# A change to a kernel

A Trainium2 kernel in raw Bass. Each change is traced through the code before it is run; then its result is given, and at the end why.

## The inputs

From the reference program:

~~~python
D_MODEL = 1024
BATCH = 1
SEQ = 256
DEPTH = 4
N_MIXERS = 3
SB_HEADS = 16
SB_HEAD_DIM = D_MODEL // SB_HEADS
SB_BLOCK = 128
SSD_EXPAND = 2
SSD_D_INNER = SSD_EXPAND * D_MODEL
SSD_HEAD_DIM = 64
SSD_HEADS = SSD_D_INNER // SSD_HEAD_DIM
SSD_GROUPS = 8
SSD_HPG = SSD_HEADS // SSD_GROUPS
SSD_STATE = 128
SSD_CONV = 4
SSD_CHUNK = 128
SSD_CONV_DIM = SSD_D_INNER + 2 * SSD_GROUPS * SSD_STATE
SSD_IN_DIM = SSD_D_INNER + SSD_CONV_DIM + SSD_HEADS
SSD_NORM_GROUP = SSD_D_INNER // SSD_GROUPS
SC_WIDTH = 3
D_FF = 2816
RMS_EPS = 1e-6
N_SB_LAYERS = (DEPTH + 2) // 3
N_SSD_LAYERS = (DEPTH + 1) // 3
N_SC_LAYERS = DEPTH // 3
kernel_name = "hybrid_sb_ssd_shortconv_macaron"
_drawn_inputs = setup_inputs
def setup_inputs(seed: int = 0) -> dict:
    key = jax.random.key(seed)
    ks = jax.random.split(key, 24)
    f32 = jnp.float32
    def wn(k, shape, fan_in):
        return jax.random.normal(k, shape, f32) * (fan_in ** -0.5)
    def gain(k, shape):
        return 1.0 + 0.01 * jax.random.normal(k, shape, f32)
    dt0 = jnp.exp(jax.random.uniform(ks[14], (N_SSD_LAYERS, SSD_HEADS), f32)
                  * (np.log(0.1) - np.log(0.001)) + np.log(0.001))
    dt_bias = dt0 + jnp.log(-jnp.expm1(-dt0))
    return {
        "x": jax.random.normal(ks[0], (BATCH, SEQ, D_MODEL), f32),
        "ffn1_norm": gain(ks[1], (DEPTH, D_MODEL)),
        "ffn1_w_gu": wn(ks[2], (DEPTH, D_MODEL, 2 * D_FF), D_MODEL),
        "ffn1_w_down": wn(ks[3], (DEPTH, D_FF, D_MODEL), D_FF),
        "mix_norm": gain(ks[4], (DEPTH, D_MODEL)),
        "ffn2_norm": gain(ks[5], (DEPTH, D_MODEL)),
        "ffn2_w_gu": wn(ks[6], (DEPTH, D_MODEL, 2 * D_FF), D_MODEL),
        "ffn2_w_down": wn(ks[7], (DEPTH, D_FF, D_MODEL), D_FF),
        "sb_w_qkv": wn(ks[8], (N_SB_LAYERS, D_MODEL, 3 * D_MODEL), D_MODEL),
        "sb_w_o": wn(ks[9], (N_SB_LAYERS, D_MODEL, D_MODEL), D_MODEL),
        "ssd_w_in": wn(ks[10], (N_SSD_LAYERS, D_MODEL, SSD_IN_DIM), D_MODEL),
        "ssd_conv_w": wn(ks[11], (N_SSD_LAYERS, SSD_CONV, SSD_CONV_DIM), SSD_CONV),
        "ssd_conv_b": 0.01 * jax.random.normal(ks[12], (N_SSD_LAYERS, SSD_CONV_DIM), f32),
        "ssd_dt_bias": dt_bias,
        "ssd_a_log": jnp.log(jax.random.uniform(ks[15], (N_SSD_LAYERS, SSD_HEADS), f32, 1.0, 16.0)),
        "ssd_d": gain(ks[16], (N_SSD_LAYERS, SSD_HEADS)),
        "ssd_norm": gain(ks[17], (N_SSD_LAYERS, SSD_D_INNER)),
        "ssd_w_out": wn(ks[18], (N_SSD_LAYERS, SSD_D_INNER, D_MODEL), SSD_D_INNER),
        "sc_w_in": wn(ks[19], (N_SC_LAYERS, D_MODEL, 3 * D_MODEL), D_MODEL),
        "sc_conv_w": wn(ks[20], (N_SC_LAYERS, SC_WIDTH, D_MODEL), SC_WIDTH),
        "sc_w_out": wn(ks[21], (N_SC_LAYERS, D_MODEL, D_MODEL), D_MODEL),
        "final_norm": gain(ks[22], (D_MODEL,)),
    }
def setup_inputs(seed=0):
    import zlib
    import numpy as np
    out = dict(_drawn_inputs(seed))
    spreads = {}
    factors = {'ffn1_norm': 5.483,
     'mix_norm': 2.973,
     'ffn2_norm': 7.427,
     'ssd_conv_b': 26.811,
     'ssd_d': 64.0,
     'ssd_norm': 56.256,
     'final_norm': 31.819}
    for name, (base, spread) in spreads.items():
        noise = np.random.default_rng([zlib.crc32(name.encode()), seed]).standard_normal(out[name].shape)
        drawn = base * np.exp(spread * noise) if base else spread * noise
        out[name] = __import__('jax').numpy.asarray(drawn.astype(out[name].dtype))
    for name, factor in factors.items():
        out[name] = (out[name] * factor).astype(out[name].dtype)
    return out
~~~

## The kernel

This version passes the check below. Parts that the changes do not touch are left out, as marked.

~~~python
from contextlib import ExitStack
import concourse.bass as bass
from concourse import mybir
F32 = mybir.dt.float32
F32R = mybir.dt.float32r
ACT = mybir.ActivationFunctionType
ALU = mybir.AluOpType
P = 128
SEQ, D, DFF = 256, 1024, 2816
HALVES = SEQ // P
KD = D // P
NB = D // 512
QUARTERS = NB * HALVES
EPS = 1e-6
HEADS, HEAD_DIM = 16, 64
HEADS_PER_J = 4
SSD_IN, SSD_INNER, SSD_G, SSD_HPG, SSD_P, SSD_N = 6176, 2048, 8, 4, 64, 128
SSD_HEADS = SSD_G * SSD_HPG
# ... lines 19 to 22 left out
BLOCK = 2048
SPLIT_SLOTS = 3
STAGE_SLOTS = 6
SSD_STAGE_SLOTS = 3
# ... lines 27 to 34 left out
    for u, kind in enumerate(UNITS):
# ... lines 36 to 56 left out
N_UNITS, N_SUMS = len(UNITS), UNITS.count("S")
HOME = {"A1": "B11", "A2": "B11", "A3": "B12", "A4": "B21"}
# ... lines 59 to 66 stand in the diff
          ("ffn", 3, 0), ("attention", 3, 1), ("ffn", 3, 1)]
BLOCKS = {"ffn": len(FFN_ORDER), "attention": 4 + 8 + 4, "ssd": 1 + 8 + 16 + 8, "conv": 16 + 4}
def build_trunk(nc, x, ffn1_norm, ffn1_w_gu, ffn1_w_down, mix_norm, ffn2_norm, ffn2_w_gu,
# ... lines 70 to 72 left out
    base, total = [], 0
    for kind, _, _ in PHASES:
# ... lines 75 to 77 left out
    n_phases = len(PHASES)
    def nth(kind, p):
        return sum(1 for k, _, _ in PHASES[:p] if k == kind)
    def before(p, **per_phase):
        return sum(per_phase.get(k, 0) for k, _, _ in PHASES[:p])
    def rows_before(p):
        return before(p, attention=1, ssd=1, conv=1)
    def raw_base(p):
        return before(p, ssd=3 * SSD_G, conv=2 * KD)
    def chan_base(p):
        return before(p, ssd=4 * SSD_G, conv=KD)
    def tap_base(p):
        return before(p, ssd=3 * 4 * SSD_G, conv=SC_W * KD)
# ... lines 91 to 93 left out
        return before(p, conv=KD)
    def mt_base(p):
        return before(p, attention=KD, ssd=SSD_G, conv=KD)
    def mtp_base(p):
        return before(p, attention=KD, ssd=SSD_G)
# ... lines 99 to 139 left out
        kh, n = divmod(i - 16, NB)
# ... lines 141 to 143 left out
        kind, i = PHASES[p][0], n - base[p]
# ... lines 145 to 148 left out
        kind, _, index = PHASES[p]
# ... lines 150 to 152 left out
    home, loaded, slot_of, loads = {}, {}, {}, []
# ... lines 154 to 166 left out
    for p, (kind, _, index) in enumerate(PHASES):
# ... lines 168 to 186 left out
    with ctx:
        ctx.enter_context(nc.allow_non_contiguous_dma(reason="parameter rows"))
        def sb(name, shape, dt=F32):
            return ctx.enter_context(nc.sbuf_tensor(name, shape, dt))
        def sem(name):
            return ctx.enter_context(nc.semaphore(name))
        stage = [sb(f"stage{i}", [P, BLOCK]) for i in range(SSD_STAGE_SLOTS)]
        w_hi = [sb(f"w_hi{i}", [P, BLOCK], F32R) for i in range(SPLIT_SLOTS)]
        w_lo = [sb(f"w_lo{i}", [P, BLOCK], F32R) for i in range(SPLIT_SLOTS)]
        x_res = sb("x_res", [P, HALVES, D])
# ... lines 197 to 203 left out
        ident = sb("ident", [P, P])
        ones = sb("ones", [P, P])
# ... lines 206 to 212 stand in the diff
        rstd = sb("rstd", [P, 2])
# ... lines 214 to 216 left out
        neg_half = sb("neg_half", [P, 2])
# ... lines 218 to 230 left out
        xn = area(HALVES * D).rearrange("p (h c) -> p h c", h=HALVES)
# ... lines 232 to 239 left out
        par_rows = area(3 * P).rearrange("p (t c) -> p t c", t=3)
        final_gain = area(D)
# ... lines 242 to 244 left out
        z_soft = area(2 * 384).rearrange("p (b c) -> p b c", b=2)
        softplus = area(2 * 384).rearrange("p (b c) -> p b c", b=2)
        att = area(2 * 384).rearrange("p (b c) -> p b c", b=2)
# ... lines 248 to 271 left out
        dts = sb("dts", [P, 9, CH])
# ... lines 273 to 278 stand in the diff
        dta_lo = sb("dta_lo", [P, CH], F32R)
# ... lines 280 to 286 left out
        bank = [ctx.enter_context(nc.psum_tensor(f"bank{i}", [P, 512], F32)) for i in range(8)]
        up = bank[4:6]
        tb = bank[6:8]
        z_bank = bank[4:7]
# ... lines 291 to 294 left out
        stage_in = [sem(f"stage_in{i}") for i in range(STAGE_SLOTS)]
        hi_done = sem("hi_done")
        lo_done = sem("lo_done")
        block_used = sem("block_used")
        x_in = [sem(f"x_in{n}") for n in range(NB)]
        norms_in = sem("norms_in")
# ... lines 301 to 303 left out
        out_done = sem("out_done")
        const_zero = sem("const_zero")
        const_done = sem("const_done")
        par_ps = sem("par_ps")
        par_sb = sem("par_sb")
        acc_ready = sem("acc_ready")
        x_updated = sem("x_updated")
        sq_done = sem("sq_done")
        rms_step = sem("rms_step")
        rstd_done = sem("rstd_done")
        diag_done = sem("diag_done")
        xs_scaled = sem("xs_scaled")
        xs2_hi_done = sem("xs2_hi_done")
# ... lines 317 to 323 stand in the diff
        xt_lo_done = sem("xt_lo_done")
# ... lines 325 to 348 left out
# ... lines 349 to 355 stand in the diff
# ... lines 356 to 368 left out
        def sum_pair(i):
# ... lines 370 to 381 stand in the diff
                eng.wait_ge(acc_ready, before(p, ffn=3, attention=2, ssd=2, conv=2) + i // 2 + 1)
# ... lines 383 to 402 left out
        def _(sp):
# ... lines 404 to 412 stand in the diff
                sp.dma_start(par_rows[16:48, 2, :], ssd_conv_b.rearrange("l (k c) -> (l k) c", c=P)).then_inc(par_in, 16)
                sp.dma_start(par_rows[48:72, 2, :], sc_conv_w[0].rearrange("w (k c) -> (w k) c", c=P)).then_inc(par_in, 16)
            after_ssd = 1 + max(q for q in range(n_phases) if PHASES[q][0] == "ssd")
            def load(m):
# ... lines 417 to 442 left out
                kh, half = {"G0": (0, 0), "G1": (1, 0), "U0": (0, 1), "U1": (1, 1),
# ... lines 444 to 450 stand in the diff
            load_mixer_vectors()
# ... lines 452 to 462 stand in the diff
            pool.memset(ident[:, :], 0.0).then_inc(const_zero, 1)
            pool.wait_ge(const_zero, 1)
            pool.affine_select(out=ident[:, :], in_=ident[:, :], compare_op=ALU.not_equal, fill=1.0,
                               base=0, pattern=[[-1, P]], channel_multiplier=1).then_inc(const_done, 1)
            pool.memset(neg_half[:, :], -0.5).then_inc(const_zero, 1)
            pool.memset(ones[:, :], 1.0).then_inc(const_zero, 1)
# ... lines 469 to 483 stand in the diff
            pool.dma_start(a_log_bc[:, :], ssd_a_log.to_broadcast([P, SSD_HEADS])).then_inc(bc_in, 16)
            pool.dma_start(d_bc[:, :], ssd_d.to_broadcast([P, SSD_HEADS])).then_inc(bc_in, 16)
            def root(mean, t, result, step_sem, first, done, scale):
# ... lines 487 to 499 stand in the diff
                    return
                if rows_before(p) >= 1:
                    pool.wait_ge(row_ps, rows_before(p))
# ... lines 503 to 513 left out
            def weight_sums(p):
                _, layer, index = PHASES[p]
                w_gu = (ffn1_w_gu, ffn2_w_gu)[index][layer]
                for u in range(N_UNITS):
# ... lines 518 to 522 left out
                    pool.dma_start(stage[other][:, :].rearrange("p (k c) -> p k c", k=4), b22,
                                   accum_op=ALU.add).then_inc(a3_in, 16)
# ... lines 525 to 531 stand in the diff
                if p < n_phases and PHASES[p][0] == "ssd":
# ... lines 533 to 545 left out
                    for g in range(SSD_G):
# ... lines 547 to 550 left out
                        for c in range(2):
                            d = decay[:, c, g, :, :]
# ... lines 553 to 558 stand in the diff
                if n >= total:
                    return
                s, q, c = slot_of[n], n % SPLIT_SLOTS, block_columns(n)
                p = max(r for r in range(n_phases) if base[r] <= n)
                u, name = FFN_ORDER[n - base[p]] if PHASES[p][0] == "ffn" else (0, None)
                sums = sums_before(nth("ffn", p), u)
                if name in SUM_STEP:
                    act.wait_ge(w_summed, len(SUM_STEP) * sums + SUM_STEP[name])
                elif name == "A2":
                    act.wait_ge(a2_in, 16 * (sums + 1))
                elif name == "A3":
                    act.wait_ge(a3_in, 16 * (sums + 1))
                else:
                    act.wait_ge(stage_in[s], loaded[n])
                if n >= SPLIT_SLOTS:
                    act.wait_ge(block_used, n - SPLIT_SLOTS + 1)
                act.activation(w_hi[q][:, 0:c], stage[s][:, 0:c], ACT.Copy).then_inc(hi_done, 1)
            def entry(p):
                kind = PHASES[p][0] if p < n_phases else None
                def square(i):
                    h, n = i % 2, i // 2
# ... lines 580 to 588 stand in the diff
                    act.activation(entry_quarter(p, i)[0],
# ... lines 590 to 607 stand in the diff
                x_hi(3)
            def rstd_row_copy(p):
                act.wait_ge(row_ps, rows_before(p) + 1)
                act.activation(rstd_row[:, :], tb[1][:, 0:SEQ], ACT.Copy).then_inc(row_done, 1)
# ... lines 612 to 670 left out
            def attention(p):
# ... lines 672 to 684 stand in the diff
                            act.wait_ge(block_used, b0 + 2 * n + 2)
                        act.activation(v_sb[:, h, D * n:D * (n + 1)].rearrange("p (q s c) -> p q s c", q=4, s=4)[:, :, 0:4:3, :],
# ... lines 687 to 697 left out
                for j in range(4):
                    split(b0 + 8 + 2 * j)
                    for m in range(HEADS_PER_J):
# ... lines 701 to 707 left out
                        act.activation(z_soft[:, h % 2, :], z_soft[:, h % 2, :], ACT.Exp, scale=-1.0).then_inc(exp_done, 1)
                        act.wait_ge(exp_done, H + 1)
# ... lines 710 to 719 stand in the diff
                attend(HEADS - 1)
                o_hi(7)
                split(b0 + 17)
            def ssd(p):
# ... lines 724 to 743 left out
                def z_copy(n, halves=(0, 1)):
                    for h in halves:
                        if h == 0:
                            act.wait_ge(zz_ps, n + 1)
                        else:
                            act.wait_ge(block_used, b0 + 2 * n + 3)
                        act.activation(z_sb[:, h, 512 * n:512 * (n + 1)], up[h][:, :], ACT.Copy,
                                       scale=rstd[:, h:h + 1]).then_inc(zz_done, 1)
# ... lines 752 to 767 left out
# ... lines 768 to 777 stand in the diff
# ... lines 778 to 838 left out
# ... lines 839 to 851 stand in the diff
                    t = SCTAPS + (SC_W - 1) * KD + j
                    act.activation(u_sb[:, b, :], ch[:, b, :], ACT.Copy, scale=par[:, t:t + 1]).then_inc(tap_first, 1)
# ... lines 854 to 856 left out
# ... lines 857 to 865 stand in the diff
            entry(n_phases)
        @block.vector
        def _(dve):
            def split(n):
                if n >= total:
                    return
                s, q, c = slot_of[n], n % SPLIT_SLOTS, block_columns(n)
                dve.wait_ge(hi_done, n + 1)
                dve.tensor_tensor(w_lo[q][:, 0:c], stage[s][:, 0:c], w_hi[q][:, 0:c].bitcast(F32),
                                  ALU.subtract).then_inc(lo_done, 1)
# ... lines 876 to 884 left out
                dve.scalar_tensor_tensor(xq, acc(i)[:, :], half_rstd[:, h:h + 1] if kind == "ffn" else 1.0, xq,
                                         ALU.mult, ALU.add).then_inc(x_updated, 1)
            def entry(p):
                kind = PHASES[p][0] if p < n_phases else None
                def upd(i):
                    if p >= 1:
                        update(p - 1, i)
                def gain(i):
                    n = i // 2
                    dve.wait_ge(xt_ps, QUARTERS * p + i + 1)
                    dve.tensor_tensor(xg[:, i, :].rearrange("p (k t) -> p k t", k=4),
                                      tb[i % 2][:, :].rearrange("p (k t) -> p k t", k=4),
                                      by_column(par[:, gains(p) + 4 * n:gains(p) + 4 * (n + 1)], P),
                                      ALU.mult).then_inc(xg_done, 1)
                def lo(i):
                    dve.wait_ge(xt_hi_done, QUARTERS * p + i + 1)
# ... lines 901 to 914 stand in the diff
                    lo(1)
                    split(base[p] + 1)
                    gain(3)
# ... lines 918 to 932 stand in the diff
                    for h in range(HALVES):
# ... lines 934 to 1025 left out
            def attention(p):
# ... lines 1027 to 1029 left out
                def qk_scale(j, c):
                    if c < 2:
                        dve.wait_ge(qk_ps, 3 * (4 * a + j) + 2)
                    else:
                        dve.wait_ge(block_used, b0 + 4 + 2 * j + 2)
                    qk = bank[c // 2][:, SEQ * (c % 2):SEQ * (c % 2 + 1)]
                    if c < 2:
                        dve.scalar_tensor_tensor(q_t[:, j % 2, c, :], qk, HEAD_DIM ** -0.5,
                                                 rstd_row[:, :], ALU.mult, ALU.mult).then_inc(qk_done, 1)
                        return
                    if j == 0:
                        dve.wait_ge(padded, 3 * a + 1)
                    for e in range(2):
                        r = slice(HEAD_DIM * e, HEAD_DIM * (e + 1))
                        mm = dve.tensor_tensor(k_t[r, j % 2, c % 2, e, :], qk[r, :], rstd_row[r, :], ALU.mult)
# ... lines 1045 to 1056 stand in the diff
                                      mt_hi[:, pair, :].bitcast(F32), ALU.subtract).then_inc(mt_lo_done, 1)
                dve.wait_ge(row_done, rows_before(p) + 1)
# ... lines 1059 to 1093 stand in the diff
            def ssd(p):
# ... lines 1095 to 1257 left out
            dve.wait_ge(par_sb, 1)
# ... lines 1259 to 1267 stand in the diff
        def _(pe):
            PASSES = ((0, 0), (0, 1), (1, 0))
            def parts_of(first):
                return (PASSES[:2], PASSES[2:]) if first else (PASSES,)
            def x_stationary(out_, x_, w, passes, start, stop):
                for a, b in passes:
                    mm = pe.matmul(out_, x_[a], w[b], start=start and (a, b) == (0, 0), stop=stop and (a, b) == (1, 0))
                return mm
# ... lines 1276 to 1280 left out
            def block_in(n):
                pe.wait_ge(lo_done, n + 1)
            def w_pair(n, c0, cols):
                q = n % SPLIT_SLOTS
                return w_hi[q][:, c0:c0 + cols], w_lo[q][:, c0:c0 + cols]
            def x_pair(k, t0=0, tokens=SEQ):
                return xt_hi[:, k, t0:t0 + tokens], xt_lo[:, k, t0:t0 + tokens]
            def transpose_entry(p, i):
                if p >= n_phases:
                    return
                h, n = i % 2, i // 2
                if p == 0:
                    pe.wait_ge(x_in[n], 16)
                else:
                    pe.wait_ge(x_updated, QUARTERS * (p - 1) + i + 1)
                if i >= 2:
                    pe.wait_ge(xg_done, QUARTERS * p + i - 1)
                for k in range(4):
                    xk = x_res[:, h, 512 * n + k * P:512 * n + (k + 1) * P]
                    mm = pe.transpose(tb[i % 2][:, k * P:(k + 1) * P], xk, ident[:, :])
                mm.then_inc(xt_ps, 1)
            def entry_early(p, i):
                if p < n_phases and i >= 1:
# ... lines 1304 to 1316 stand in the diff
                    mm = pe.matmul(tb[1][:, h * P:(h + 1) * P], ones[:, :], rstd_diag[:, h, :], start=True, stop=True)
                mm.then_inc(row_ps, 1)
            def ffn(p):
# ... lines 1320 to 1330 left out
                def up_banks_free(u):
                    if u == 0:
                        pe.wait_ge(xg_done, QUARTERS * (p + 1))
                        if p == 0:
# ... lines 1335 to 1340 stand in the diff
                            if PASSES[0] in passes:
                                pe.wait_ge(xt_hi_done, QUARTERS * p + 2 * kh + h + 1)
# ... lines 1343 to 1367 left out
                    return lambda k: tuple(t[:, k, :] for t in sum_pair(i))
# ... lines 1369 to 1375 stand in the diff
                            mm = x_stationary(acc(i)[:, :], (mt_hi[t], mt_lo[t]), w_pair(n, D * c + 512 * nb, 512), PASSES,
# ... lines 1377 to 1385 left out
                def hidden_transpose(u):
                    pe.wait_ge(gated, 2 * (N_UNITS * f + u + 1))
                    for b in range(down_parts(u)):
                        for c in range(2):
                            for h in range(HALVES):
                                col = P * (2 * b + c)
                                mm = pe.transpose(tb[b][:, c * SEQ + h * P:c * SEQ + (h + 1) * P],
                                                  hid[:, h, col:col + P], ident[:, :])
# ... lines 1394 to 1401 stand in the diff
# ... lines 1402 to 1467 left out
            def attention(p):
                a, b0 = nth("attention", p), base[p]
                for nb in range(NB):
                    for kh in range(2):
                        n = b0 + 2 * nb + kh
# ... lines 1473 to 1484 stand in the diff
                                                      start=kh == 0 and k == 0, stop=kh == 1 and k == 3)
                                if kh == 1 and h == 0 and PASSES[2] in passes:
                                    mm.then_inc(v_ps, 1)
# ... lines 1488 to 1494 stand in the diff
# ... lines 1495 to 1501 left out
                def scores(h):
# ... lines 1503 to 1509 left out
                    elif h == 2:
# ... lines 1511 to 1526 stand in the diff
                                  skip_group_check=True)
# ... lines 1528 to 1720 left out
# ... lines 1721 to 1728 stand in the diff
# ... lines 1729 to 1732 left out
                        for passes in parts_of(j == 0):
                            if passes == PASSES[2:]:
# ... lines 1735 to 1746 stand in the diff
# ... lines 1747 to 1778 left out
~~~

## The check

Each version is built for the chip and then run in the instruction-level simulator with its race detector on. The run must end, and the outputs must be finite and agree with the reference within bounds. A version can fail by a data race, a semaphore race, a deadlock, NaN or inf, wrong values, a read of memory that it has not written, or a refusal by the build. The simulator fills memory that was never written with NaN and refuses most reads of bytes that still belong to an earlier tile.

## Change 1, to the kernel above

~~~diff
--- before.py
+++ after.py
@@ -59,8 +59,8 @@
 LAST_USE = {"B11": "A2", "B12": "A3", "B22": "B22", "B21": "A4"}
 BY_DMA = 1
 SUM_STEP = {"A1": 1, "A4": 2}
-FILLERS = ((0, 1), (2,), (3,), (4,))
-LAST_FILLERS = ((5, 6), (7, 8), (9, 10), (11,))
+FILLERS = ((0, 1), (2, 3), (4,), (5,))
+LAST_FILLERS = ((6, 7), (8, 9), (10,), (11,))
 PHASES = [("ffn", 0, 0), ("attention", 0, 0), ("ffn", 0, 1),
           ("ffn", 1, 0), ("ssd", 1, 0), ("ffn", 1, 1),
           ("ffn", 2, 0), ("conv", 2, 0), ("ffn", 2, 1),
@@ -206,7 +206,6 @@
         upper = sb("upper", [P, P])
         neg_lower = sb("neg_lower", [P, P])
         neg_ones = sb("neg_ones", [P, P])
-        keep = sb("keep", [P, P])
         bar = sb("bar", [P, P])
         ss = sb("ss", [P, QUARTERS])
         ms = sb("ms", [P, 4])
@@ -273,6 +272,8 @@
         acum = sb("acum", [P, CH])
         neg_lower_r = sb("neg_lower_r", [P, P], F32R)
         neg_ones_r = sb("neg_ones_r", [P, P], F32R)
+        ident_r = sb("ident_r", [P, P], F32R)
+        bar_r = sb("bar_r", [P, P], F32R)
         sp_hi, sp_lo = (m[:, KD:KD + 5, :].rearrange("p k t -> p (k t)")[:, 0:3 * 384].rearrange("p (b c) -> p b c", b=3)
                         for m in (mt_hi, mt_lo))
         dta_hi = sb("dta_hi", [P, CH], F32R)
@@ -317,7 +318,8 @@
         xs2_lo_done = sem("xs2_lo_done")
         row_ps = sem("row_ps")
         row_done = sem("row_done")
-        xn_done = sem("xn_done")
+        xn_done, xn_act, xn_gained = sem("xn_done"), sem("xn_act"), sem("xn_gained")
+        first_hi, first_lo = sem("first_hi"), sem("first_lo")
         xt_ps = sem("xt_ps")
         xg_done = sem("xg_done")
         xt_hi_done = sem("xt_hi_done")
@@ -349,7 +351,7 @@
         v_ps, v_done = sem("v_ps"), sem("v_done")
         qk_ps, qk_done = sem("qk_ps"), sem("qk_done")
         z_ps, abs_done, exp_done, ln_done = sem("z_ps"), sem("abs_done"), sem("exp_done"), sem("ln_done")
-        sp_step, sp_masked, sp_hi_done, sp_done = sem("sp_step"), sem("sp_masked"), sem("sp_hi_done"), sem("sp_done")
+        sp_ready, sp_hi_done, sp_done = sem("sp_ready"), sem("sp_hi_done"), sem("sp_done")
         const_rounded = sem("const_rounded")
         padded = sem("padded")
         cum_ps, log_att_done, att_done = sem("cum_ps"), sem("log_att_done"), sem("att_done")
@@ -370,12 +372,14 @@
             return tuple(t[:, 2 * KD - 8 + 2 * i:2 * KD - 6 + 2 * i, :].rearrange("p a t -> p (a t)")
                          .rearrange("p (k t) -> p k t", k=4) for t in (mt_hi, mt_lo))
         gain_of = {("ffn", 0): 0, ("ffn", 1): 2 * 4 * KD}
+        def down_order(p):
+            return (0, 2, 1, 3) if p == n_phases - 1 else (0, 1, 2, 3)
         def acc_wait(eng, p, i):
             kind = PHASES[p][0]
             if i == 3:
                 eng.wait_ge(block_used, base[p + 1])
             elif kind == "ffn":
-                eng.wait_ge(acc_ready, before(p, ffn=3, attention=2, ssd=2, conv=2) + i + 1)
+                eng.wait_ge(acc_ready, before(p, ffn=3, attention=2, ssd=2, conv=2) + down_order(p).index(i) + 1)
             elif i == 1:
                 eng.wait_ge(block_used, base[p + 1] - 1)
             else:
@@ -404,9 +408,6 @@
             def load_x(n):
                 cols = slice(512 * n, 512 * (n + 1))
                 sp.dma_start(x_res[:, :, cols], x[0].rearrange("(h p) c -> p h c", p=P)[:, :, cols]).then_inc(x_in[n], 16)
-            def load_norms():
-                for r0, src in ((0, ffn1_norm), (32, mix_norm), (64, ffn2_norm)):
-                    sp.dma_start(par_rows[r0:r0 + 32, 0, :], src.rearrange("l (k c) -> (l k) c", c=P)).then_inc(norms_in, 16)
             def load_mixer_vectors():
                 sp.dma_start(par_rows[0:N_TAP, 1, :], ssd_conv_w[0].rearrange("w (k c) -> (w k) c", c=P)).then_inc(par_in, 16)
                 sp.dma_start(par_rows[0:16, 2, :], ssd_norm.rearrange("l (k c) -> (l k) c", c=P)).then_inc(par_in, 16)
@@ -444,7 +445,6 @@
                             "B11": (0, 1), "B12": (0, 0), "B21": (1, 1), "B22": (1, 0)}[name]
                 sp.dma_start(to, rows(w_gu[layer], 512 * kh, 4, DFF * half + unit_col(u), 512)).then_inc(done, 16)
             load_x(0)
-            load_norms()
             load(0)
             load_x(1)
             load(1)
@@ -452,11 +452,14 @@
             for m in range(2, len(loads)):
                 load(m)
             sp.dma_start(final_gain, final_norm.rearrange("(a d) -> a d", a=1).to_broadcast([P, D])).then_inc(gain_in, 16)
-            for h in range(HALVES):
-                for n in range(NB):
-                    cols = slice(512 * n, 512 * (n + 1))
-                    sp.wait_ge(xn_done, NB * h + n + 1)
-                    sp.dma_start(out[0, h * P:(h + 1) * P, cols], xn[:, h, cols]).then_inc(out_done, 16)
+            def store(i):
+                h, cols = i % 2, slice(512 * (i // 2), 512 * (i // 2 + 1))
+                sp.dma_start(out[0, h * P:(h + 1) * P, cols], xn[:, h, cols]).then_inc(out_done, 16)
+            for count, i in enumerate((0, 2)):
+                sp.wait_ge(xn_act, count + 1)
+                store(i)
+            sp.wait_ge(xn_done, 1)
+            store(3)
             sp.wait_ge(out_done, 16 * QUARTERS)
         @block.gpsimd
         def _(pool):
@@ -469,15 +472,12 @@
             pool.memset(upper[:, :], 1.0).then_inc(const_zero, 1)
             pool.memset(neg_lower[:, :], -1.0).then_inc(const_zero, 1)
             pool.memset(neg_ones[:, :], -1.0).then_inc(const_zero, 1)
-            pool.memset(keep[:, :], 1.0).then_inc(const_zero, 1)
             pool.memset(bar[:, :], 0.0).then_inc(const_zero, 1)
-            pool.wait_ge(const_zero, 8)
+            pool.wait_ge(const_zero, 7)
             pool.affine_select(out=upper[:, :], in_=upper[:, :], compare_op=ALU.is_ge, fill=0.0,
                                base=0, pattern=[[1, P]], channel_multiplier=-1).then_inc(const_done, 1)
             pool.affine_select(out=neg_lower[:, :], in_=neg_lower[:, :], compare_op=ALU.is_ge, fill=0.0,
                                base=0, pattern=[[-1, P]], channel_multiplier=1).then_inc(const_done, 1)
-            pool.affine_select(out=keep[:, :], in_=keep[:, :], compare_op=ALU.is_gt, fill=0.0,
-                               base=0, pattern=[[1, P]], channel_multiplier=-1).then_inc(const_done, 1)
             pool.affine_select(out=bar[:, :], in_=bar[:, :], compare_op=ALU.is_gt, fill=-1e30,
                                base=0, pattern=[[1, P]], channel_multiplier=-1).then_inc(const_done, 1)
             pool.dma_start(dt_bias_bc[:, :], ssd_dt_bias.to_broadcast([P, SSD_HEADS])).then_inc(bc_in, 16)
@@ -487,13 +487,19 @@
                 pool.tensor_scalar(t[:, 2:4], mean, scale, EPS, ALU.mult, ALU.add).then_inc(step_sem, 1)
                 pool.wait_ge(step_sem, first)
                 pool.tensor_tensor(result, t[:, 2:4], neg_half[:, :], ALU.pow).then_inc(done, 1)
+            def final_rstd():
+                for h in range(HALVES):
+                    pool.wait_ge(sq_done, QUARTERS * n_phases + 2 * (h + 1))
+                    pool.tensor_scalar(ms[:, 2 + h:3 + h], ss[:, 2 + h:3 + h], ss[:, h:h + 1], EPS,
+                                       ALU.add, ALU.add).then_inc(rms_step, 1)
+                    pool.wait_ge(rms_step, 2 * n_phases + h + 1)
+                    pool.tensor_tensor(rstd[:, h:h + 1], ms[:, 2 + h:3 + h], neg_half[:, 0:1],
+                                       ALU.pow).then_inc(rstd_done, 1)
             def phase_rstd(p):
                 pool.wait_ge(sq_done, QUARTERS * (p + 1))
                 pool.tensor_tensor(ms[:, 0:2], ss[:, 0:2], ss[:, 2:4], ALU.add).then_inc(rms_step, 1)
                 pool.wait_ge(rms_step, 2 * p + 1)
                 root(ms[:, 0:2], ms, rstd[:, :], rms_step, 2 * p + 2, rstd_done, 1.0 / D)
-                if p == n_phases:
-                    return
                 pool.wait_ge(rstd_done, p + 1)
                 if PHASES[p][0] == "ffn":
                     pool.tensor_scalar(half_rstd[:, :], rstd[:, :], 0.5, None, ALU.mult).then_inc(half_done, 1)
@@ -525,7 +531,7 @@
                     pool.wait_ge(lo_done, base[p] + FFN_ORDER.index((u, "A1")) + 1)
                     pool.dma_start(stage[to][:, :].rearrange("p (k c) -> p k c", k=4), b22,
                                    accum_op=ALU.add).then_inc(a2_in, 16)
-            for p in range(n_phases + 1):
+            for p in range(n_phases):
                 phase_rstd(p)
                 if p < n_phases and PHASES[p][0] == "ffn":
                     weight_sums(p)
@@ -553,6 +559,7 @@
                             pool.tensor_tensor(d, d, cb[:, c:c + 1, :].to_broadcast([P, SSD_HPG, P]),
                                                ALU.mult).then_inc(wdec_done, 1)
                     y_root(SSD_G - 1)
+            final_rstd()
         @block.scalar
         def _(act):
             def split(n):
@@ -580,9 +587,16 @@
                     if p == 0:
                         act.wait_ge(x_in[n], 16)
                     else:
-                        act.wait_ge(x_updated, QUARTERS * (p - 1) + i + 1)
+                        act.wait_ge(x_updated, QUARTERS * (p - 1) + down_order(p - 1).index(i) + 1)
                     act.activation(squares[:, i, :], x_res[:, h, 512 * n:512 * (n + 1)], ACT.Square,
+                                   scale=1.0 if kind is not None else D ** -0.5,
                                    accum_out=ss[:, i:i + 1]).then_inc(sq_done, 1)
+                def normed(i, count):
+                    h, n = i % 2, i // 2
+                    act.wait_ge(rstd_done, n_phases + h + 1)
+                    act.wait_ge(xn_gained, count)
+                    xq = xn[:, h, 512 * n:512 * (n + 1)]
+                    act.activation(xq, xq, ACT.Copy, scale=rstd[:, h:h + 1]).then_inc(xn_act, 1)
                 def x_hi(i):
                     h, n = i % 2, i // 2
                     act.wait_ge(xg_done, QUARTERS * p + i + 1)
@@ -590,18 +604,36 @@
                                    xg[:, i, :].rearrange("p (k t) -> p k t", k=4),
                                    ACT.Copy).then_inc(xt_hi_done, 1)
                 if kind is None:
-                    for i in range(QUARTERS):
+                    for i in down_order(p - 1)[0:3]:
                         square(i)
+                    normed(0, 1)
+                    square(3)
+                    normed(2, 2)
+                    normed(1, 3)
+                    act.wait_ge(xn_act, 3)
+                    act.dma_start(out[0, P:2 * P, 0:512], xn[:, 1, 0:512]).then_inc(out_done, 16)
                     return
                 if p == 0:
                     x_hi(0)
-                    x_hi(1)
+                    act.wait_ge(stage_in[slot_of[0]], loaded[0])
+                    for k in range(4):
+                        w = slice(512 * k, 512 * (k + 1))
+                        mm = act.activation(w_hi[0][:, w], stage[slot_of[0]][:, w], ACT.Copy)
+                        mm.then_inc(first_hi if k < 3 else hi_done, 1)
+                        if k == 0:
+                            x_hi(1)
                     split(1)
+                    square(0)
+                    square(1)
+                    x_hi(2)
+                    x_hi(3)
+                    square(2)
+                    square(3)
+                    return
                 square(0)
                 square(1)
-                if p > 0:
-                    x_hi(0)
-                    x_hi(1)
+                x_hi(0)
+                x_hi(1)
                 square(2)
                 x_hi(2)
                 square(3)
@@ -672,13 +704,15 @@
                 a = nth("attention", p)
                 b0 = base[p]
                 split(b0 + 2)
-                rstd_row_copy(p)
                 split(b0 + 3)
                 act.add_instruction(mybir.InstLoadActFuncSet(
                     act_func_set_id=LOG_EXP_SET, name=nc.get_next_instruction_name(),
                     engine=mybir.EngineType.Activation))
+                act.wait_ge(rstd_done, p + 1)
                 for n in range(NB):
                     for h in range(HALVES):
+                        if n == 0 and h == 1:
+                            rstd_row_copy(p)
                         if h == 0:
                             act.wait_ge(v_ps, NB * a + n + 1)
                         else:
@@ -710,10 +744,11 @@
                         act.activation(z_soft[:, h % 2, :], z_soft[:, h % 2, :], ACT.Ln, bias=1.0).then_inc(ln_done, 1)
                         if h >= 2:
                             attend(h - 2)
-                        act.wait_ge(sp_masked, H + 1)
+                        act.wait_ge(sp_ready, H + 1)
                         act.activation(sp_hi[:, h % 3, :], softplus[:, h % 2, :], ACT.Copy).then_inc(sp_hi_done, 1)
-                        if m == (1 if j < 3 else 3):
+                        if m == 1 and j < 3:
                             split(b0 + 9 + 2 * j)
+                split(b0 + 15)
                 attend(HEADS - 2)
                 o_hi(6)
                 split(b0 + 16)
@@ -768,10 +803,12 @@
                 split(b0 + 5)
                 for i in range(6):
                     split(b0 + 6 + i)
+                    if i % 2 == 0:
+                        z_copy(1 + i // 2, (0,))
                     for s in sets_beside(i):
                         decay_exp(s)
                     if i % 2 == 0:
-                        z_copy(1 + i // 2)
+                        z_copy(1 + i // 2, (1,))
                 def conv_first(g, c):
                     k = ssd_chunk(g, c)
                     if c < 3:
@@ -839,13 +876,14 @@
             def conv_mixer(p):
                 b0 = base[p]
                 split(b0 + 2)
-                rstd_row_copy(p)
                 def bu_hi(j):
                     act.wait_ge(mt_src, src_base(p) + j + 1)
                     act.activation(mt_hi[:, j, :], bu[:, j % 2, :], ACT.Copy).then_inc(mt_hi_done, 1)
                 for j in range(KD):
                     b = j % 2
                     split(b0 + 3 + 2 * j)
+                    if j == 0:
+                        rstd_row_copy(p)
                     if j >= 1:
                         bu_hi(j - 1)
                     act.wait_ge(tap_done, tap_base(p) + 3 * j + 1)
@@ -857,9 +895,10 @@
                 split(b0 + 18)
                 for i in range(19, 22):
                     split(b0 + i)
+            for r0, src in ((0, ffn1_norm), (32, mix_norm), (64, ffn2_norm)):
+                act.dma_start(par_rows[r0:r0 + 32, 0, :], src.rearrange("l (k c) -> (l k) c", c=P)).then_inc(norms_in, 16)
             act.wait_ge(par_ps, 1)
             act.activation(par[:, 0:N_NORM], tb[0][:, 0:N_NORM], ACT.Copy).then_inc(par_sb, 1)
-            split(0)
             for p, (kind, _, _) in enumerate(PHASES):
                 entry(p)
                 {"ffn": ffn, "attention": attention, "ssd": ssd, "conv": conv_mixer}[kind](p)
@@ -901,14 +940,31 @@
                     hi, lo_ = entry_quarter(p, i)
                     dve.tensor_tensor(lo_, xg[:, i, :].rearrange("p (k t) -> p k t", k=4),
                                       hi.bitcast(F32), ALU.subtract).then_inc(xt_lo_done, 1)
+                if p == 0:
+                    gain(0)
+                    gain(1)
+                    for k in range(4):
+                        w = slice(512 * k, 512 * (k + 1))
+                        if k < 3:
+                            dve.wait_ge(first_hi, k + 1)
+                        else:
+                            dve.wait_ge(hi_done, 1)
+                        dve.tensor_tensor(w_lo[0][:, w], stage[slot_of[0]][:, w], w_hi[0][:, w].bitcast(F32),
+                                          ALU.subtract).then_inc(first_lo if k < 3 else lo_done, 1)
+                    lo(0)
+                    lo(1)
+                    gain(2)
+                    gain(3)
+                    split(1)
+                    lo(2)
+                    lo(3)
+                    return
                 if kind is not None:
                     upd(0)
                     upd(1)
                     gain(0)
                     upd(2)
                     gain(1)
-                    if p == 0:
-                        split(0)
                     lo(0)
                     upd(3)
                     gain(2)
@@ -918,15 +974,24 @@
                     lo(2)
                     lo(3)
                     return
-                for i in range(QUARTERS):
-                    upd(i)
-                dve.wait_ge(rstd_done, p + 1)
+                def gained(i, count):
+                    h, cols = i % 2, slice(512 * (i // 2), 512 * (i // 2 + 1))
+                    dve.wait_ge(x_updated, QUARTERS * (p - 1) + count)
+                    dve.tensor_tensor(xn[:, h, cols], x_res[:, h, cols], final_gain[:, cols], ALU.mult)\
+                       .then_inc(xn_gained, 1)
                 dve.wait_ge(gain_in, 16)
-                for h in range(HALVES):
-                    for n in range(NB):
-                        cols = slice(512 * n, 512 * (n + 1))
-                        dve.scalar_tensor_tensor(xn[:, h, cols], x_res[:, h, cols], rstd[:, h:h + 1],
-                                                 final_gain[:, cols], ALU.mult, ALU.mult).then_inc(xn_done, 1)
+                upd(0)
+                gained(0, 1)
+                upd(2)
+                gained(2, 2)
+                upd(1)
+                upd(3)
+                gained(1, 3)
+                gained(3, 4)
+                dve.wait_ge(rstd_done, n_phases + 2)
+                dve.wait_ge(xn_gained, 4)
+                dve.tensor_scalar(xn[:, 1, 512:1024], xn[:, 1, 512:1024], rstd[:, 1:2], None,
+                                  ALU.mult).then_inc(xn_done, 1)
             def ffn(p):
                 f, b0 = nth("ffn", p), base[p]
                 def hidden(u, i, cols, source):
@@ -1045,12 +1110,8 @@
                     mm.then_inc(qk_done, 1)
                 def weigh(h):
                     dve.wait_ge(cum_ps, HEADS * a + h + 1)
-                    e = att[:, h % 2, :].rearrange("p (b c) -> p b c", b=3)
-                    z = z_bank[h % 3][:, 0:384].rearrange("p (b c) -> p b c", b=3)
-                    dve.scalar_tensor_tensor(e[:, 0:3:2, :], z[:, 0:3:2, :], 0.0,
-                                             bar[:, :].unsqueeze(1).to_broadcast([P, 2, P]), ALU.min, ALU.add)\
-                       .then_inc(sp_step, 1)
-                    dve.tensor_scalar(e[:, 1, :], z[:, 1, :], 0.0, None, ALU.min).then_inc(log_att_done, 1)
+                    dve.tensor_scalar(att[:, h % 2, :], z_bank[h % 3][:, 0:384], 0.0, None,
+                                      ALU.min).then_inc(log_att_done, 1)
                 def o_lo(pair):
                     dve.wait_ge(mt_hi_done, mt_base(p) + pair + 1)
                     dve.tensor_tensor(mt_lo[:, pair, :], o_bank(pair)[:, 0:SEQ],
@@ -1059,35 +1120,33 @@
                 for c in range(4):
                     qk_scale(0, c)
                 for j in range(4):
-                    split(b0 + 8 + 2 * j)
                     for m in range(HEADS_PER_J):
                         h = HEADS_PER_J * j + m
                         H = HEADS * a + h
+                        if h >= 2:
+                            weigh(h - 2)
                         if h >= 5 and h % 2:
                             o_lo((h - 5) // 2)
-                        if j < 3 and m >= 2:
-                            qk_scale(j + 1, 2 * m - 4)
-                            qk_scale(j + 1, 2 * m - 3)
-                        if h >= 2:
-                            weigh(h - 2)
+                        if m == 0 or m == 2 and j < 3:
+                            split(b0 + 8 + 2 * j + m // 2)
+                        elif m == 3 and j < 3:
+                            qk_scale(j + 1, 2)
+                            qk_scale(j + 1, 3)
                         dve.wait_ge(ln_done, H + 1)
                         dve.scalar_tensor_tensor(softplus[:, h % 2, :], z_bank[h % 3][:, 0:384], 0.0,
-                                                 z_soft[:, h % 2, :], ALU.max, ALU.add).then_inc(sp_step, 1)
-                        dve.wait_ge(sp_step, HEADS * 2 * a + h + 1 + max(0, h - 1))
-                        diag = softplus[:, h % 2, :].rearrange("p (b c) -> p b c", b=3)[:, 0:3:2, :]
-                        dve.tensor_tensor(diag, diag, keep[:, :].unsqueeze(1).to_broadcast([P, 2, P]),
-                                          ALU.mult).then_inc(sp_masked, 1)
+                                                 z_soft[:, h % 2, :], ALU.max, ALU.add).then_inc(sp_ready, 1)
                         dve.wait_ge(sp_hi_done, H + 1)
                         dve.tensor_tensor(sp_lo[:, h % 3, :], softplus[:, h % 2, :], sp_hi[:, h % 3, :].bitcast(F32),
                                           ALU.subtract).then_inc(sp_done, 1)
                         if m == 2 and j < 3:
-                            split(b0 + 9 + 2 * j)
+                            qk_scale(j + 1, 0)
+                            qk_scale(j + 1, 1)
                 weigh(HEADS - 2)
                 split(b0 + 15)
                 o_lo(6)
                 weigh(HEADS - 1)
+                o_lo(7)
                 split(b0 + 16)
-                o_lo(7)
             def chain(semaphore, value, instruction):
                 instruction.then_inc(semaphore, 1)
                 dve.wait_ge(semaphore, value)
@@ -1259,9 +1318,11 @@
             for p, (kind, _, _) in enumerate(PHASES):
                 entry(p)
                 if p == 0:
-                    dve.wait_ge(const_done, 5)
+                    dve.wait_ge(const_done, 4)
                     dve.tensor_copy(neg_lower_r[:, :], neg_lower[:, :]).then_inc(const_rounded, 1)
                     dve.tensor_copy(neg_ones_r[:, :], neg_ones[:, :]).then_inc(const_rounded, 1)
+                    dve.tensor_copy(ident_r[:, :], ident[:, :]).then_inc(const_rounded, 1)
+                    dve.tensor_copy(bar_r[:, :], bar[:, :]).then_inc(const_rounded, 1)
                 {"ffn": ffn, "attention": attention, "ssd": ssd, "conv": conv_mixer}[kind](p)
             entry(n_phases)
         @block.tensor
@@ -1304,13 +1365,13 @@
                     transpose_entry(p, i - 1)
             def entry_rest(p):
                 if p == 0:
-                    for i in range(QUARTERS - 1):
+                    for i in range(2):
                         transpose_entry(p, i)
             def entry_last(p):
                 transpose_entry(p, QUARTERS - 1)
             def rstd_to_row(p):
                 if rows_before(p) == 0:
-                    pe.wait_ge(const_done, 5)
+                    pe.wait_ge(const_done, 4)
                 pe.wait_ge(diag_done, 2 * rows_before(p) + 2)
                 pe.wait_ge(xg_done, QUARTERS * (p + 1))
                 for h in range(HALVES):
@@ -1335,6 +1396,32 @@
                             pe.wait_ge(par_sb, 2)
                     else:
                         pe.wait_ge(ht_lo_done, hidden_banks_before(f, u))
+                def opening_block():
+                    for k in range(4):
+                        if k < 3:
+                            pe.wait_ge(first_hi, k + 1)
+                        else:
+                            pe.wait_ge(hi_done, 1)
+                        for h in range(HALVES):
+                            if k == 0:
+                                pe.wait_ge(xt_hi_done, h + 1)
+                            x_stationary(bank[4 + h][:, :], x_pair(k, h * P, P), w_pair(0, 512 * k, 512),
+                                         PASSES[0:1], start=k == 0, stop=False)
+                        if k < 3:
+                            pe.wait_ge(first_lo, k + 1)
+                        else:
+                            block_in(0)
+                        for h in range(HALVES):
+                            x_stationary(bank[4 + h][:, :], x_pair(k, h * P, P), w_pair(0, 512 * k, 512),
+                                         PASSES[1:2], start=False, stop=False)
+                    for i in (2, 3):
+                        transpose_entry(0, i)
+                    for h in range(HALVES):
+                        pe.wait_ge(xt_lo_done, h + 1)
+                        for k in range(4):
+                            mm = x_stationary(bank[4 + h][:, :], x_pair(k, h * P, P), w_pair(0, 512 * k, 512),
+                                              PASSES[2:], start=False, stop=False)
+                    mm.then_inc(block_used, 1)
                 def first_block(n, kh):
                     for passes in parts_of(True):
                         for h in range(HALVES):
@@ -1369,7 +1456,7 @@
                 def down(u, j, n):
                     first, last = u == 0 and j == 0, u == N_UNITS - 1 and j == down_parts(u) - 1
                     pe.wait_ge(ht_lo_done, hidden_banks_before(f, u) + j + 1)
-                    for i in range(QUARTERS):
+                    for i in down_order(p) if last else range(QUARTERS):
                         h, nb = i % 2, i // 2
                         for c in range(2):
                             t = (slice(None), hidden_at(u) + 2 * j + c, slice(h * P, (h + 1) * P))
@@ -1394,8 +1481,11 @@
                         mm.then_inc(ht_ps, 1)
                 for i, (u, name) in enumerate(FFN_ORDER):
                     n = b0 + i
-                    block_in(n)
-                    if name in ("G0", "G1") and u == 0:
+                    if n > 0:
+                        block_in(n)
+                    if n == 0:
+                        opening_block()
+                    elif name in ("G0", "G1") and u == 0:
                         first_block(n, int(name[1]))
                         if name == "G1" and p == 0:
                             pe.wait_ge(xg_done, QUARTERS)
@@ -1473,12 +1563,12 @@
                         block_in(n)
                         if nb == 0:
                             pe.wait_ge(xt_hi_done, QUARTERS * p + 2 * kh + 2)
-                        else:
-                            pe.wait_ge(row_done, rows_before(p) + 1)
                         for passes in parts_of(nb == 0):
                             if passes == PASSES[2:]:
                                 pe.wait_ge(xt_lo_done, QUARTERS * p + 2 * kh + 2)
                             for h in range(HALVES):
+                                if nb == 1 and kh == 0 and h == 1:
+                                    pe.wait_ge(row_done, rows_before(p) + 1)
                                 for k in range(4):
                                     mm = x_stationary(bank[4 + 2 * nb + h][:, :], x_pair(4 * kh + k, h * P, P),
                                                       w_pair(n, 512 * k, 512), passes,
@@ -1488,7 +1578,7 @@
                                 if nb == 0 and kh == 0 and h == 0 and PASSES[0] in passes:
                                     entry_last(p)
                         mm.then_inc(block_used, 1)
-                        if nb == 0 and kh == 0:
+                        if nb == 0 and kh == 1:
                             rstd_to_row(p)
                 def qk_slice(j, s):
                     kh, c = divmod(s, 4)
@@ -1511,16 +1601,18 @@
                         pe.wait_ge(v_done, 4 * a + 3)
                     if h == 0:
                         pe.wait_ge(padded, 3 * (a + 1))
+                        pe.wait_ge(const_rounded, 4)
                     kk, qq = k_t[:, j % 2, m // 2, m % 2, :], q_t[:, j % 2, m // 2, :]
                     z = z_bank[h % 3]
                     pe.matmul(z[:, 0:SEQ], kk[:, 0:P], qq, start=True, stop=True, skip_group_check=True)
                     pe.matmul(z[:, SEQ:SEQ + P], kk[:, P:SEQ], qq[:, P:SEQ], start=False, stop=True,
+                              skip_group_check=True)
+                    pe.matmul(z[:, 0:SEQ + P].rearrange("p (b c) -> p b c", b=3)[:, 0:3:2, :], ident_r[:, :],
+                              bar_r[:, :].unsqueeze(1).to_broadcast([P, 2, P]), start=False, stop=True,
                               skip_group_check=True).then_inc(z_ps, 1)
                 def cumulate(h):
                     H = HEADS * a + h
                     pe.wait_ge(sp_done, H + 1)
-                    if H == 0:
-                        pe.wait_ge(const_rounded, 2)
                     z = z_bank[h % 3]
                     for part in (sp_hi, sp_lo):
                         pe.matmul(z[:, 0:SEQ + P], neg_lower_r[:, :], part[:, h % 3, :], start=False, stop=True,
@@ -1721,8 +1813,6 @@
             def conv_mixer(p):
                 b0 = base[p]
                 for j in range(KD):
-                    if j == 1:
-                        pe.wait_ge(row_done, rows_before(p) + 1)
                     if j >= 2:
                         pe.wait_ge(mt_src, src_base(p) + j - 1)
                     for kh in range(2):
@@ -1735,12 +1825,14 @@
                                 pe.wait_ge(xt_lo_done, QUARTERS * p + 2 * kh + 2)
                             for c in range(3):
                                 last = PASSES[2] in passes
+                                if j == 1 and kh == 0 and c == 2:
+                                    pe.wait_ge(row_done, rows_before(p) + 1)
                                 by_channel(n, kh, c, 3 * P, bank[5 * (j % 2) + c][:, 0:SEQ],
                                            (block_used if c == 2 else (raw_ps if kh == 1 else None)) if last else None,
                                            passes)
                                 if j == 0 and kh == 0 and c == 0 and PASSES[0] in passes:
                                     entry_last(p)
-                        if j == 0 and kh == 0:
+                        if j == 0 and kh == 1:
                             rstd_to_row(p)
                 pe.wait_ge(mt_src, src_base(p) + KD - 1)
                 out_projection(p)
~~~

### Trace

1. The diff, in order.
- `FILLERS`/`LAST_FILLERS`: the same twelve items, 0 to 11, regrouped.
- `keep` goes; `ident_r` and `bar_r` come (F32R, 512 bytes a partition each).
- Semaphores `xn_act`, `xn_gained`, `first_hi`, `first_lo`, `sp_ready` come; `sp_step` and `sp_masked` go.
- `down_order` permutes the last phase's quarters; `acc_wait` and `square` follow it.
- Norm loads move to the ACT queue; stores split between SP and ACT.
- Pool: constant counts change; `final_rstd` replaces the last `phase_rstd`.
- ACT, DVE and PE: block 0 is split in quarters (`opening_block`).
- Attention: the diagonal mask moves into PSUM; `weigh`, `qk_scale`, `split` and `o_lo` are reordered; the row of rstd comes later. Conv: the row comes later. SSD: `z_copy` is halved.

2. Constants. Memsets now are ident, neg_half, ones, upper, neg_lower, neg_ones, bar: seven, matching `const_zero, 7`. Selects are ident, upper, neg_lower, bar: four, matching both `const_done, 4` waits. `const_rounded` gets four increments and `scores` waits for 4. That wait stands before every `cumulate` of the first attention, so the removed `const_rounded, 2` is covered. Net growth is 512 bytes; the total cannot be formed.

3. Opening, ACT. `x_hi(0)` needs `xg_done` 1. ACT then waits for `stage_in`, and the copies of columns 0:512, 512:1024 and 1024:1536 raise `first_hi` to 1, 2, 3; the fourth raises `hi_done` to 1. DVE runs `gain(0)`, `gain(1)`, then four subtractions, each behind its count, ending with `lo_done` 1. DVE has no stage wait of its own, but `first_hi` follows ACT's. ScalarE and VectorE queues are strict FIFO, so the last quarter's counts stand for the whole block.

4. Opening, PE. Could the transposes of quarters 2 and 3 cause a cycle? PE issues transposes 0 and 1, then for k = 0..3 runs pass (0,0) after `first_hi`/`hi_done`, and pass (0,1), which uses x high with w low, after `first_lo`/`block_in(0)`. None of these need quarter 2. `transpose_entry(0, 2)` and `(0, 3)` need `xg_done` 1 and 2, which are already met. DVE's `lo(0)`, `lo(1)` precede `gain(2)`, so `xt_lo_done` 1 and 2 arrive. `split(1)` then needs `hi_done` 2, which ACT gives before its squares. ACT's later `x_hi(2)` has `gain(2)`. No cycle.

5. Banks in the opening: each of 4 and 5 gets one start at k = 0, and the half clears only its own bank's bits, as the Trainium skill states for `first_mm`. `block_used` rises once, as a block must. The body of `first_block`, which continues the sum, is left out.

6. Mask in PSUM. `scores` starts the bank on columns 0:256, then writes 256:384 with start=False onto cleared bits, which overwrites. The third matmul adds `ident_r.T @ bar_r` to blocks 0 and 2, whose bits are now set, so it accumulates. Blocks 0 and 2 are the two diagonal blocks; block 1 is keys 0:128 against queries 128:256 and needs no mask. Bar is 0 where column > row, else -1e30. The operands are F32R tiles written by DVE as `neg_lower_r` is; the moving operand is 2 × 128 = 256 columns. `z_ps` now rides on that last matmul.

7. Does -1e30 breed inf or NaN? The absolute value is 1e30, exp(-1e30) is 0, ln(0 + 1) is 0, and max(-1e30, 0) is 0, so softplus is 0 there, as `keep` made it. `cumulate` adds finite sums; `min(z, 0)` leaves about -1e30 and the final exp gives 0. Unmasked elements have 0 added. Values hold.

8. Softplus chain. DVE raises `sp_ready`; ACT copies to `sp_hi` after H+1; DVE waits for `sp_hi_done` H+1 before subtracting. That round trip also orders DVE's read behind its own write. `att[h % 2]` is rewritten by `weigh(h-2)`; ACT's `attend(h-4)` precedes `sp_hi` of head h-2 in FIFO order, and DVE waited for that. Closed.

9. Reordered DVE loop. At h = 2, `split(b0+9)` now stands before softplus. ACT issues its own split 9 after `sp_hi` of head 1, before the `ln` of head 2 that softplus awaits anyway, so no new dependency arises. At h = 12 DVE splits b0+14; m = 2 of j = 3 splits nothing; b0+15 follows the loop. The set is unchanged. `qk_scale(j+1, 2)` and `(…, 3)` at m = 3 still precede softplus of that head, so scores of the next j can stand ahead of that cumulate. At the tail, ACT's split 16 precedes `o_hi(7)`, so DVE's `o_lo(7)` before split 16 cannot block ACT.

10. Row of rstd. It is written to tb[1], bank 7. In attention nb = 1, h = 1 is the first to use bank 7, and the `row_done` wait now stands there; nb = 1, h = 0 uses bank 6, whose readers are behind `xg_done` in `rstd_to_row`. ACT copies V half 0 (`v_ps`), then waits for `row_ps`, which PE raises after kh = 1 of nb = 0. The lost implication that rstd is ready is replaced by `act.wait_ge(rstd_done, p + 1)`. In conv, j = 1 uses banks 5, 6, 7; the wait stands before c = 2, bank 7. Both close.

11. SSD `z_copy`. Half 0 of n = 2 now waits for `zz_ps` 3 before that step's `decay_exp` calls. Might PE need that decay first? The PE order beside those blocks is left out, so no fault is claimed.

12. Fillers. Block 12's fourth item now falls at group 1, so ACT's split 15, which needs block 12 used, is eased. Their use on PE is left out.

13. Last phase. `down` runs quarters 0, 2, 1, 3; `acc_wait` uses counts 1, 2, 3, and quarter 3 is still last with `block_used`. DVE updates 0, 2, 1, 3, so `x_updated` matches each `index(i) + 1`. Squares 0 and 2 give `sq_done` +2; pool adds ss[2] + ss[0] + EPS, each already divided by D through scale D ** -0.5. `rms_step` reaches 2·n_phases + 1, then + 2; `rstd_done` n_phases + 1, then + 2.

14. Output. `normed(0)` needs `xn_gained` 1 and `normed(2)` needs 2, written in that order; `normed(1)` needs 3 and the second rstd. SP stores 0 and 2 behind `xn_act` 1, 2 and quarter 3 behind `xn_done`; ACT stores quarter 1 behind `xn_act` 3. Four stores make 64, the final wait. Pool's rstd column 1 and ACT's column 0 do not overlap. Could an early `xn` write hit live bytes, since `xn` is an `area`? The overlay and the place of `squares` are left out; nothing printed shows a clash.

15. Norm loads on ACT still give three increments of 16 to `norms_in`, and ACT's next wait, `par_ps`, comes after they are issued.

16. Weighing: no printed line fails. The riskiest new access is the masking matmul onto z, closed by the start=False accumulation over set bits and by `const_rounded, 4`. The residual doubt is in the hidden SSD order and the `xn` overlay. The forecast is a pass.

Verdict before the run: it passes the check (chance of passing: 77 in 100).

### Result

The version passed the check. It also gave the right result on a Trainium2 chip.

## Why change 1 passed

A near version failed with a data race:

~~~text
RaceCondition: Single-core race (core 0)
READ(rstd) without proper synchronization with prior op WRITE(rstd) which is Pool instruction #32, but this READ is only synchronized with Pool instructions through #23.
Prior Instruction I-992 :  PL TensorTensor wait:S[rms_step]>=4 out=[dt.float32@rstd_set:[[2, 128], [1, 2]]] in=[dt.float32@ms_set+2:[[4, 128], [1, 2]], dt.float32@neg_half_set:[[2, 128], [1, 2]]] op=AluOpType.pow  update:S[rstd_done]++1
[cut]
~~~

From that version to this one:

~~~diff
--- before.py
+++ after.py
@@ -709,4 +709,5 @@
                     act_func_set_id=LOG_EXP_SET, name=nc.get_next_instruction_name(),
                     engine=mybir.EngineType.Activation))
+                act.wait_ge(rstd_done, p + 1)
                 for n in range(NB):
                     for h in range(HALVES):
~~~

The tightest place is the first V copy in `attention`, on the Activation engine. Its scale argument is left out above, but the like copy in `z_copy` has `scale=rstd[:, h:h + 1]`, and the message reports a read of `rstd`. In the old order `rstd_row_copy(p)` came first, and its `row_ps` wait led through PE's `diag_done` wait back to Pool's root, although the lines that write `rstd_diag` are left out. The change moves that call to `n == 0 and h == 1`. The h = 0 copy then has only `v_ps`, a count that PE raises at kh = 1, h = 0, before its `diag_done` wait, since the change also moves `rstd_to_row(p)` to after kh = 1. `act.wait_ge(rstd_done, p + 1)` restores the order.

The near version differs by that line alone. Its message names the Pool `pow` into `rstd_set`, waiting for `rms_step` >= 4. Since `root` waits for 2p + 2, this is p = 1, the first attention, and the instruction raises `rstd_done` to 2, the value that the added wait demands. The reader knew Pool only through #23, while the write is #32. The reader's name is cut; it is likely the n = 0, h = 0 V copy. The later copies follow `rstd_row_copy`.

The deciding rule, that a cross-engine read needs a wait leading back to its producer, comes from the Trainium skill, which says engines run in parallel and synchronise only through semaphores; the message applies it.

The trace in hindsight. Step 10 decided it: it saw that moving the row copy loses the implication that rstd is ready, and named `act.wait_ge(rstd_done, p + 1)` as the replacement. That is the line whose absence failed the near version. Step 16 called the masking matmul the riskiest access instead.

Steps 5, 11, 12 and 14 rested on left-out lines; in step 12 the filler items' meaning is a guess. Step 9's claim that `o_lo(7)` before split 16 cannot block ACT also needs PE's unprinted order. The passing run and the chip result settle the doubts over the SSD `z_copy` order, the `xn` overlay and the reordered tail for this build.

To carry over. When a change moves a call whose wait also ordered later reads on that engine, list each read it now follows and check that each has its own wait back to the producer of its scale operand.
